# A change to a kernel

A Trainium2 kernel in raw Bass. Each change is traced through the code before it is run; then its result is given, and at the end why.

## The inputs

From the reference program:

~~~python
D_MODEL = 1024
BATCH = 1
SEQ = 128
DEPTH = 2
DEC_BATCH = 1
DEC_SEQ = 128
PAST_LEN = 128
GRID_W = 64
ROPE_THETA = 10000.0
NORM_EPS = 1e-6
Q_BLOCK = 128
RET_HEADS = 4
RET_QK_DIM = 64
RET_V_DIM = 64
RET_CHUNK = 128
DIFF_HEADS = 4
DIFF_QK_DIM = 32
DIFF_V_DIM = 2 * DIFF_QK_DIM
MLA_HEADS = 8
MLA_Q_LORA = 256
MLA_KV_LORA = 128
MLA_NOPE_DIM = 64
MLA_ROPE_DIM = 32
MLA_V_DIM = 64
RET_QK_W = RET_HEADS * RET_QK_DIM
RET_V_W = RET_HEADS * RET_V_DIM
DIFF_QK_W = DIFF_HEADS * 2 * DIFF_QK_DIM
DIFF_V_W = DIFF_HEADS * DIFF_V_DIM
MLA_V_W = MLA_HEADS * MLA_V_DIM
MIX_W = RET_V_W + DIFF_V_W + MLA_V_W
IN_SPLITS = (RET_QK_W, RET_QK_W, RET_V_W, RET_V_W, DIFF_QK_W, DIFF_QK_W, DIFF_V_W, MLA_Q_LORA, MLA_KV_LORA, MLA_ROPE_DIM)
IN_W = sum(IN_SPLITS)
N_EXPERTS = 64
TOP_K = 6
N_GROUPS = 8
TOPK_GROUPS = 4
EXPERT_FF = 256
SHARED_FF = 256
ROUTED_SCALE = 2.5
EXPERT_BLOCK = 128
kernel_name = 'hybrid_ret_diff_mla_moe_dit_step'
~~~

The reference program's inputs, by name, type and shape:

~~~text
x_prompt: float32 [1, 128, 1024]
x_sample: float32 [1, 128, 1024]
cache_diff_k: float32 [1, 2, 4, 128, 64]
cache_diff_v: float32 [1, 2, 4, 128, 64]
cache_mla_ckv: float32 [1, 2, 128, 128]
cache_mla_kpe: float32 [1, 2, 128, 32]
state_ret_fwd: float32 [1, 2, 4, 64, 64]
state_ret_bwd: float32 [1, 2, 4, 64, 64]
c: float32 [1, 1024]
c_ctx: float32 [1024]
w_ada: float32 [2, 1024, 6144]
b_ada: float32 [2, 6144]
norm_mix: float32 [2, 1024]
norm_ffn: float32 [2, 1024]
norm_final: float32 [1024]
w_in: float32 [2, 1024, 2208]
ret_decay_fwd: float32 [2, 4]
ret_decay_bwd: float32 [2, 4]
diff_lambda: float32 [2, 4, 32]
diff_subln: float32 [2, 64]
mla_q_norm: float32 [2, 256]
mla_w_uq: float32 [2, 256, 768]
mla_kv_norm: float32 [2, 128]
mla_w_ukv: float32 [2, 128, 1024]
w_out: float32 [2, 1024, 1024]
router_w: float32 [2, 1024, 64]
router_bias: float32 [2, 64]
exp_w_gate: float32 [2, 64, 1024, 256]
exp_w_up: float32 [2, 64, 1024, 256]
exp_w_down: float32 [2, 64, 256, 1024]
sh_w_gate: float32 [2, 1024, 256]
sh_w_up: float32 [2, 1024, 256]
sh_w_down: float32 [2, 256, 1024]
~~~

## The kernel

This version passes the check below. Parts that the changes do not touch are left out, as marked.

~~~python
import math
from contextlib import ExitStack
import numpy as np
import concourse.bass as bass
from concourse import mybir
F32 = mybir.dt.float32
BF16 = mybir.dt.bfloat16
I32 = mybir.dt.int32
U32 = mybir.dt.uint32
ALU = mybir.AluOpType
ACT = mybir.ActivationFunctionType
AX = mybir.AxisListType
P = 128
D = 1024
NC_ = D // P
G = 2
T = G * P
DEPTH = 2
# ... lines 19 to 21 left out
RET_H, RET_D = 4, 64
DIF_H, DIF_D, DIF_V = 4, 32, 64
MLA_H, MLA_N, MLA_R, MLA_V = 8, 64, 32, 64
MLA_QK = MLA_N + MLA_R
Q_LORA, KV_LORA = 256, 128
# ... lines 27 to 32 left out
FIXED = 4
TURNS = 10
QUAD_CAP, PAIR_CAP = 32, 64
ROUNDS = 2 + 2 * TURNS
PER_TURN = 6
UP_TURN, DOWN_TURN = 1, 2
ARENA = 18816
TAKEN, NEVER = 3.0e38, -3.0e38
def quad_at(m):
    return FIXED + PER_TURN * m
def pair_at(m):
    return FIXED + PER_TURN * m + 4
# ... lines 45 to 50 left out
def shape_constants():
# ... lines 52 to 82 left out
    first = np.maximum(FIXED - i, 0) * 1e6 + (P - i)
# ... lines 84 to 123 left out
def trunk(nc, t, out):
    ctx = ExitStack()
    with ctx:
# ... lines 127 to 130 left out
        RING = 4
# ... lines 132 to 134 left out
        xT = sb("xT", [P, NC_, T])
        xh = sb("xh", [P, 2, NC_, T])
        xn, hT = xh[:, 0], xh[:, 1]
        at = CO["order"] + P
# ... lines 139 to 158 left out
        small = sb("small", [P, 512])
        arena = sb("arena", [P, ARENA])
        flag_i = sb("flag_i", [1, DEPTH], I32)
        order_i = sb("order_i", [1, DEPTH, E], I32)
        at = [0]
# ... lines 164 to 167 left out
        def split(ap, *sizes):
            o, parts = 0, []
            for n in sizes:
                parts.append(ap[:, o:o + n])
                o += n
            return parts
# ... lines 174 to 196 left out
        a_q, a_k, a_s = split(dn[:, 1].rearrange("p j n -> p (j n)"), 2 * T, 2 * T, 8 * P)
# ... lines 198 to 200 left out
        a_v, a_x, a_kd, a_dm = split(dn[:, 2].rearrange("p j n -> p (j n)"), G * 256, 4 * P, 2 * 256, 4 * P)
# ... lines 202 to 205 left out
        prob = xn.rearrange("p c t -> p (c t)").rearrange("p (b n) -> p b n", b=2)
        mixT = xn
        at[0] = 0
        h_tok = carve(G * D).rearrange("p (g c t) -> p g c t", g=G, c=NC_)
        final_gain = carve(D)
# ... lines 211 to 215 left out
        yy = carve(D).rearrange("p (c t) -> p c t", c=NC_)
# ... lines 217 to 224 left out
        top8 = carve(G * 8).rearrange("p (g a) -> p g a", g=G)
        gleft = carve(G * 8).rearrange("p (g a) -> p g a", g=G)
        eleft = carve(G * E).rearrange("p (g e) -> p g e", g=G)
        hit = carve(1024)
        posu = carve(G * E).rearrange("p (g e) -> p g e", g=G)
# ... lines 230 to 235 stand in the diff
        turned_in = hit[0:E, 512:1024].rearrange("p (a t) -> p a t", a=4)
        pos = carve(G * E).rearrange("p (e g) -> p e g", g=G)
        wgt = carve(G * E).rearrange("p (e g) -> p e g", g=G)
        over_gated = carve(G * P).rearrange("p (g s) -> p g s", g=G)
# ... lines 240 to 244 left out
        fifth_dn = carve(2 * D).rearrange("p (j n) -> p j n", j=2)
        fourth_dn = carve(2 * D).rearrange("p (j n) -> p j n", j=2)
        PS = ctx.enter_context(nc.psum_tensor("PS", [P, 8, 512], F32))
        def C(name, w=P, parts=P):
            return cst[0:parts, CO[name]:CO[name] + w]
        def col(name, w=1):
            o = CO["cols"] + COL[name]
            return cst[:, o:o + w]
# ... lines 253 to 270 left out
        names = """const_in x_in small_in gain_in router_in router_done weights_used store_done
# ... lines 272 to 279 left out
            ret_s sT_ready ret_x cross_ready t_k ktok_ready d_rot d_roped uq qm_ready
            ret_o ret_sum ret_std ret_mixed kv_p kv_ready kpe_rot kpe_roped q_rot q_roped
            ukv_k km_a km_rows ukv_v vm_ready
            s_half s_ready nb_ready exp_done p_scaled dt_turned dt_out pt_turned pt_even pt_odd pv_done o_done dif_sum dif_std dif_normed
            t_mix mixT_a mixT_d wo_done x_bank
# ... lines 285 to 291 stand in the diff
               "w sel pe xg silu hid out y".split()} for l in range(DEPTH)]
        items = stream_items()
        number = {it: n for n, it in enumerate(items)}
        ends = [number[("shared", l, 0)] + 1 for l in range(DEPTH)]
        starts = [0] + ends[:-1]
        item_slot, expert_slot = {}, []
        for l in range(DEPTH):
            off = 0 if l == 0 else expert_slot[l - 1][1]
            for n in range(starts[l], ends[l]):
                item_slot[n] = (off + n - starts[l]) % RING
            expert_slot.append([(off + ends[l] - starts[l] + j) % RING for j in range(RING)])
        loaded_at, cum, fixed_at = {}, [0] * RING, []
        for l in range(DEPTH):
# ... lines 305 to 307 left out
            for j in range(RING - 1):
                cum[expert_slot[l][j]] += 32
            fixed_at.append([cum[expert_slot[l][j]] for j in range(RING - 1)])
        UQ, UKV = 2 * MLA_H * MLA_QK, MLA_H * (MLA_N + MLA_V)
        def w_ada_view(it):
            _, l, q = it
            third, quarter = divmod(q, 4)
            return t["w_ada"][l].rearrange("(p c) n -> p c n", c=NC_)[:, 2 * quarter:2 * quarter + 2,
                                                                      third * THIRD:(third + 1) * THIRD]
        items_ada = [("ada", n // 12, n % 12) for n in range(12 * DEPTH)]
        ada_flushed = (0, 4, 16)
        stores_in_layer = 6
        def ada_here(step, l, *places):
            for at in places:
                for n in ADA_AT[l].get(at, []):
                    step(n)
        PIECE_AT = {2: 1, 3: 2, 0: 3, 1: 4}
        def projected(eng, l, k, part):
            if part == 0:
# ... lines 327 to 332 left out
        def x_steps(k):
            return sum(len(steps_of(i)) for i in range(1, k + 1))
# ... lines 335 to 349 left out
        def unit_small(i, what):
            o = 340 + 16 * what + 8 * (i % 2)
            return small[:, o:o + maps_of(i)]
        def chain(eng, own):
            count = [0]
            def link(ins):
                count[0] += 1
                ins.then_inc(own, 1)
                eng.wait_ge(own, count[0])
            told = {}
            def settle(name):
                told[name] = told.get(name, 0) + 1
                eng.wait_ge(S[name], told[name])
# ... lines 363 to 369 left out
        def expert_in(sp, l, at):
            return sp.value_load(order_i[0:1, l, at], min_val=0, max_val=E - 1)
# ... lines 372 to 389 left out
        def _(sp):
# ... lines 391 to 402 left out
            def load_fixed(j, l):
                slot = expert_slot[l][j]
                for half in range(2):
                    sp.dma_start(gu_block(j, l, half), gate_or_up(l, j, half)).then_inc(gu_loaded[slot], 16)
            def load_fixed_dn(j, l):
                sp.dma_start(dn_block(j if j < RING - 1 else RING), down(l, j)).then_inc(S["fixed_dn_in"], 16)
            def load_quad(j, l, x, part):
                if part == 2:
                    sp.dma_start(dn_block(j), down(l, x)).then_inc(S["quad_dn_in"], 16)
                else:
                    sp.dma_start(gu_block(j, l, part), gate_or_up(l, x, part)
                                 ).then_inc(S["quad_up_in" if part else "quad_gate_in"], 16)
            def load_pair(j, l, x, part):
                if part == 2:
                    sp.dma_start(dn_block(j), down(l, x)).then_inc(S["pair_dn_in"], 16)
                else:
                    sp.dma_start(gu_block(j, l, part), gate_or_up(l, x, part)
                                 ).then_inc(S["pair_up_in" if part else "pair_gate_in"], 16)
            sp.dma_start(xT[:, :, :].rearrange("p c t -> p (c t)"), t["packed_x"]).then_inc(S["x_in"], 16)
            sp.dma_start(cst[:, :], t["packed_first"]).then_inc(S["const_in"], 16)
            for l in range(DEPTH):
                for n in range(starts[l], ends[l]):
# ... lines 425 to 427 left out
                    if n - starts[l] >= RING:
                        sp.wait_ge(S["weights_used"], n - RING + 1)
# ... lines 430 to 436 left out
                    elif it[0] == "w_in":
# ... lines 438 to 441 left out
                    elif it[0] == "w_out":
# ... lines 443 to 450 left out
                    elif it[0] == "mla":
# ... lines 452 to 454 left out
                    else:
                        for half, name in enumerate(("gate", "up")):
                            sp.dma_start(gu[:, slot, half * NC_ * FF:(half + 1) * NC_ * FF],
# ... lines 458 to 461 left out
                        sp.dma_start(dn[:, RING - 1].rearrange("p j n -> p (j n)"),
                                     t["sh_w_down"][l].rearrange("(p j) n -> p (j n)", j=2)
                                     ).then_inc(S["sh_dn_in"], 16)
                for j in range(RING - 1):
                    sp.wait_ge(S["weights_used"], ends[l] - RING + j + 1)
# ... lines 467 to 474 left out
                for half in range(2):
                    sp.dma_start(gu_block(RING, l, half), gate_or_up(l, FIXED - 1, half)).then_inc(S["last_fixed_in"], 16)
                load_fixed_dn(FIXED - 1, l)
                r0, used = ROUNDS * l, [S[n] for n in ("gate_done", "up_done", "down_done")]
                sp.wait_ge(S["order_ready"], l + 1)
                x3 = expert_in(sp, l, slice(quad_at(0) + 3, quad_at(0) + 4))
# ... lines 481 to 484 left out
                xf = expert_in(sp, l, slice(pair_at(0), pair_at(0) + 1))
                xs = [expert_in(sp, l, slice(quad_at(0) + j, quad_at(0) + j + 1)) for j in range(3)] + [x3]
                for part in range(3):
                    sp.wait_ge(used[part], r0 + 1)
                    for j in range(2):
                        load_quad(j, l, xs[j], part)
                sp.wait_ge(used[0], r0 + 2)
                load_quad(2, l, xs[2], 0)
                load_pair(RING, l, xf, 0)
                sp.wait_ge(used[1], r0 + 2)
                load_quad(2, l, xs[2], 1)
                load_pair(RING, l, xf, 1)
# ... lines 497 to 506 stand in the diff
                    for part in range(2):
                        for j in range(1, 4):
                            load_quad(j, l, xs[j], part)
                    sp.wait_ge(used[2], m * 2 + (r0 + 3))
                    load_pair(0, l, xl, 2)
                    for part in range(2):
                        sp.wait_ge(used[part], m * 2 + (r0 + 4))
                        load_quad(0, l, xs[0], part)
                    for j in range(1, 4):
# ... lines 516 to 528 stand in the diff
            for name in ("hid_ready",):
                pool.sem_inc(S[name], BEFORE)
            for o in ov:
                for name in ("pe", "xg", "hid", "y"):
                    pool.sem_inc(o[name], BEFORE)
            for l in range(DEPTH):
                if l > 0:
                    pool.wait_ge(S["x_bank"], x_steps(2 * l))
# ... lines 537 to 542 left out
        def _(act):
            link, settle = chain(act, S["act_own"])
# ... lines 545 to 548 left out
            settle("cond_ready")
            def ada(n):
# ... lines 551 to 555 left out
                A(rada[:, :], PS[:, 7, :], ACT.Copy).then_inc(S["ada_r"], 1)
                settle("ada_r")
            def norm(k):
                if k % 2:
                    A(small[:, 500:501], col("eps"), ACT.Sqrt)
                for b, cs in enumerate(steps_of(k)):
                    if k == 0:
                        act.wait_ge(S["x_in"], 16)
                    else:
                        act.wait_ge(S["x_bank"], x_steps(k - 1) + b + 1)
                    A(hT[:, cs[0]:cs[-1] + 1, :], xT[:, cs[0]:cs[-1] + 1, :], ACT.Square).then_inc(S["sq_ready"], len(cs))
                act.wait_ge(S["ss_ready"], k + 1)
                A(small[:, 0:T], PS[:, 5, 0:T], ACT.Sqrt, bias=col("eps"), scale=1.0 / D).then_inc(S["std_ready"], 1)
# ... lines 569 to 573 left out
                l, w = divmod(k, 2)
                act.wait_ge(S["amp_ready"], k + 1)
                for c in range(NC_):
                    act.wait_ge(S["xn_ready"], NC_ * k + c + 1)
                    A(hT[:, c, 0:P], xn[:, c, 0:P], ACT.Identity, scale=amp[:, w, c, 0:1],
                      bias=mod[:, l, 3 * w, c, 0:1]).then_inc(S["h_a"], 1)
            for l in range(DEPTH):
                U0 = UNITS * l
                def exps(i):
                    act.wait_ge(S["nb_ready"], U0 + i + 1)
                    w = 8 * P // maps_of(i)
                    for j in range(maps_of(i)):
                        ins = A(prob[:, i % 2, j * w:j * w + w], map_at(i, j), ACT.Exp,
                                bias=unit_small(i, NEG_MAX)[:, j:j + 1], scale=unit_scale(i),
                                accum_out=unit_small(i, SUM)[:, j:j + 1])
                    ins.then_inc(S["exp_done"], 1)
                def turned_maps(i):
                    act.wait_ge(S["dt_turned"], 3 * l + i + 1)
                    A(probT[:, i % 2, 0:4], PS[:, unit_bank(i), :].rearrange("p (t q) -> p t q", t=4),
                      ACT.Copy).then_inc(S["dt_out"], 1)
                def odd_half(i):
                    act.wait_ge(S["pt_turned"], 2 * (3 * l + i - 2))
                    A(probT[:, i % 2, 4:8], PS[:, unit_bank(i) + 1, :].rearrange("p (t q) -> p t q", t=4),
                      ACT.Copy).then_inc(S["pt_odd"], 1)
                def store(dst, src):
                    act.dma_start(dst, src).then_inc(S["store_done"], 16)
# ... lines 600 to 603 left out
                A(dqT, PS[:, 4, :].rearrange("p (c t) -> p c t", c=2), ACT.Copy).then_inc(S["dq_ready"], 1)
# ... lines 605 to 607 left out
                A(small[:, 300:302], small[:, 298:300], ACT.Exp).then_inc(S["decay_exps"], 1)
                def values_and_latent(g):
# ... lines 610 to 612 left out
                    A(cqn[:, g], PS[:, 4 + g, 256:512], ACT.Copy).then_inc(S["cq_raw"], 1)
# ... lines 614 to 624 left out
                A(small[:, 312:314], small[:, 310:312], ACT.Sqrt, bias=col("eps"),
                  scale=1.0 / KV_LORA).then_inc(S["latent_std"], 1)
# ... lines 627 to 630 left out
                A(cqT, PS[:, 5, :].rearrange("p (c t) -> p c t", c=2), ACT.Copy).then_inc(S["cqT_ready"], 1)
# ... lines 632 to 634 left out
                A(kpeT[0:MLA_QK, 0:3:2, :], PS[0:MLA_QK, 4, 2 * P:4 * P].rearrange("p (k t) -> p k t", k=2),
                  ACT.Copy).then_inc(S["ckvT_ready"], 1)
                def queries(b):
                    act.wait_ge(S["uq"], 4 * l + b + 1)
                    A(qmT[0:MLA_QK, 2 * b:2 * b + 2, :], PS[0:MLA_QK, 5 - b % 2, :].rearrange("p (h t) -> p h t", h=2),
                      ACT.Copy).then_inc(S["qm_ready"], 1)
# ... lines 641 to 650 left out
                for h in range(MLA_H):
# ... lines 652 to 654 left out
                    A(kmT[0:64, h], PS[at:at + 64, k_bank(h // 2), 0:3 * P].rearrange("p (k t) -> p k t", k=3),
                      ACT.Copy).then_inc(S["km_a"], 1)
                for k in range(3):
# ... lines 658 to 661 left out
                    A(vm[:, k], PS[:, 5 - k % 2, :], ACT.Copy).then_inc(S["vm_ready"], 1)
# ... lines 663 to 672 left out
                A(qT, PS[:, 5, :].rearrange("p (c t) -> p c t", c=2), ACT.Copy).then_inc(S["qk_ready"], 1)
# ... lines 674 to 676 left out
                A(kT, PS[:, 4, :].rearrange("p (c t) -> p c t", c=2), ACT.Copy,
                  scale=RET_D ** -0.5).then_inc(S["qk_ready"], 1)
# ... lines 679 to 682 left out
                A(small[:, 478:486], small[:, 470:478], ACT.Sqrt, bias=col("eps"),
                  scale=1.0 / DIF_V).then_inc(S["dif_std"], 1)
# ... lines 685 to 694 left out
                A(mixT[:, 2:4, :], PS[:, 3, :].rearrange("p (k t) -> p k t", k=2), ACT.Copy).then_inc(S["mixT_a"], 1)
                act.wait_ge(S["ret_sum"], l + 1)
                A(small[:, 328:336], small[:, 320:328], ACT.Sqrt, bias=col("eps"),
                  scale=1.0 / RET_D).then_inc(S["ret_std"], 1)
                act.wait_ge(S["kv_p"], l + 1)
                A(kv_out[0:64], PS[0:64, 4, :].rearrange("p (d h e) -> p d h e", d=2, h=4),
                  ACT.Copy).then_inc(S["kv_ready"], 1)
                act.wait_ge(S["kv_ready"], l + 1)
                for d, name in enumerate(("ret_fwd", "ret_bwd")):
# ... lines 704 to 710 left out
                if l == DEPTH - 1:
                    act.dma_start(final_gain, t["norm_final"].partition_broadcast(P)).then_inc(S["gain_in"], 16)
                for g in range(G):
                    act.wait_ge(S["t_h"], 2 * l + g + 1)
                    A(h_tok[:, g], PS[:, 2 * g:2 * g + 2, :].rearrange("p b (c t) -> p (b c) t", c=4), ACT.Copy
                      ).then_inc(S["h_tok_a"], 1)
                def results(n):
                    half = slice(64 * n, 64 * n + 64)
                    return A(yy[:, :, half], PS[:, 7 - n, :].rearrange("p (t c) -> p c t", c=NC_), ACT.Copy)
                act.wait_ge(S["counted"], l + 1)
                A(turned_in, PS[0:E, 7, :].rearrange("p (a t) -> p a t", a=4), ACT.Copy).then_inc(S["turned_masks"], 1)
                act.wait_ge(S["sh_gate"], l + 1)
                A(shs, PS[:, 5, :].rearrange("p (j t) -> p j t", j=2), ACT.Silu).then_inc(S["sh_silu"], 1)
                r0, g0 = ROUNDS * l, ROUNDS * l
                act.wait_ge(S["gathered"], 2 * g0 + 1)
                A(xg[:, 0:4], PS[:, 4, :].rearrange("p (c t) -> p c t", c=4), ACT.Copy).then_inc(S["xg_a"], 1)
                def hidden_and_results(m, u, last=False):
                    act.wait_ge(S["up_done"], m * 2 + (r0 + u + 1))
                    A(sact, PS[:, 5, 0:FF], ACT.Silu).then_inc(S["silu_ready"], 1)
                    if not last:
                        act.wait_ge(S["gathered"], m * 4 + (2 * (g0 + u + 1) + 1))
                        A(xg[:, 0:4], PS[:, 4, :].rearrange("p (c t) -> p c t", c=4), ACT.Copy).then_inc(S["xg_a"], 1)
                    for n in range(2):
                        act.wait_ge(S["down_a" if n == 0 else "down_done"], m * 2 + (r0 + u + 1))
                        results(n).then_inc(S["y_out"], 1)
                for u in range(2):
                    hidden_and_results(0, u)
                with act.Fori(0, TURNS - 1) as m:
                    for u in (2, 3):
                        hidden_and_results(m, u)
                hidden_and_results(TURNS - 1, 2)
                o = ov[l]
                with act.If(over_flag(act, l) > 0):
                    with act.Fori(0, E) as e:
                        for w in range(OW):
                            act.wait_ge(o["pe"], e * (PE_STEPS * OW) + (PE_STEPS * w + GATHERED))
                            A(over_xg[:, 0:4], PS[:, 4, :].rearrange("p (c t) -> p c t", c=4), ACT.Copy
                              ).then_inc(o["xg"], 1)
                            act.wait_ge(o["pe"], e * (PE_STEPS * OW) + (PE_STEPS * w + UPPED))
                            A(sact, PS[:, 5, 0:FF], ACT.Silu).then_inc(o["silu"], 1)
                            for n in range(2):
# ... lines 752 to 768 stand in the diff
            link, settle = chain(v, S["dve_own"])
            tt, ts, stt = v.tensor_tensor, v.tensor_scalar, v.scalar_tensor_tensor
            v.wait_ge(S["x_in"], 16)
            v.wait_ge(S["const_in"], 16)
            def ada(third):
                la, q = divmod(third, 3)
                v.wait_ge(S["ada_sel"], third + 1)
                tt(mod[:, la, 2 * q:2 * q + 2], PS[:, 6, 0:32].rearrange("p (s c g) -> p s c g", s=2, g=G),
                   bc(b_ada[:, la, 2 * q:2 * q + 2], 3, G), ALU.add).then_inc(S["ada_mod"], 1)
                settle("ada_mod")
# ... lines 779 to 783 left out
            def amplify(k):
                l, w = divmod(k, 2)
# ... lines 786 to 788 left out
                stt(amp[:, w], mod[:, l, 3 * w + 1], 1.0, bc(gains[:, 2 * w + l], 2, G), ALU.add,
                    ALU.mult).then_inc(S["amp_ready"], 1)
                settle("amp_ready")
            def norm(k):
                v.wait_ge(S["std_ready"], k + 1)
                link(v.reciprocal(small[:, 0:T], small[:, 0:T]))
                l, w = divmod(k, 2)
                def normed(c):
                    tt(xn[:, c], xT[:, c], small[:, 0:T], ALU.mult).then_inc(S["xn_ready"], 1)
                def modulated(c):
                    v.wait_ge(S["xn_ready"], NC_ * k + c + 1)
                    ts(hT[:, c, P:T], xn[:, c, P:T], amp[:, w, c, 1:2], mod[:, l, 3 * w, c, 1:2], ALU.mult,
# ... lines 801 to 814 left out
            for l in range(DEPTH):
                lam_init = lam_init_of(l)
                U0 = UNITS * l
                def negated_max(i):
# ... lines 819 to 825 left out
                    settle("nb_ready")
# ... lines 827 to 831 left out
                def scaled(i):
# ... lines 833 to 836 left out
                    tt(maps, maps, bc(unit_small(i, INV_SUM), 2, 8 * P // n), ALU.mult).then_inc(S["p_scaled"], 1)
# ... lines 838 to 874 left out
                def rope(dst_views, src, cos, sin, tmp, done):
                    link(tt(tmp, src, sin, ALU.mult))
                    link(tt(dst_views, dst_views, cos, ALU.mult))
                    tt(dst_views, dst_views, tmp, ALU.add).then_inc(S[done], 1)
# ... lines 879 to 886 left out
                v.tensor_reduce(small[:, 298:300], prod, AX.X, ALU.add).then_inc(S["decay_args"], 1)
# ... lines 888 to 902 left out
                tt(dkT[:, :, 2], dkT[:, :, 2], tmp[:, 2:4], ALU.add).then_inc(S["d_roped"], 1)
# ... lines 904 to 1016 left out
                v.wait_ge(S["store_done"], 16 * stores_in_layer * (l + 1))
                v.wait_ge(S["ada_mod"], ADA_BY[l])
                def add_squares(cs, last=False):
                    v.wait_ge(S["sq_ready"], NC_ * (2 * l + 1) + cs[-1] + 1)
# ... lines 1021 to 1027 left out
                for b, cs in enumerate(STEPS[0]):
# ... lines 1029 to 1037 left out
                    ins.then_inc(S["x_bank"], 1)
# ... lines 1039 to 1046 left out
                for g in range(G):
                    for a in range(GROUPS):
                        last = v.max(gtop[:, g, a], selv[:, g, 8 * a:8 * a + 8])
                link(last)
                link(tt(gsc, gtop[:, :, :, 0], gtop[:, :, :, 1], ALU.add))
                def take_top(src, k, dst):
                    for g in range(G):
                        last = v.max(top8[:, g], src[:, g])
                    link(last)
                    link(v.memset(top8[:, :, k:8], NEVER))
                    for g in range(G):
                        last = v.match_replace(dst[:, g], top8[:, g], src[:, g], TAKEN)
# ... lines 1059 to 1069 left out
                tt(score, score, bc(gsum[:, 2:4], 2, E), ALU.mult).then_inc(S["weighed"], 1)
# ... lines 1071 to 1079 left out
                r0, g0, s0_ = ROUNDS * l, ROUNDS * l, ROUNDS * l
# ... lines 1081 to 1116 left out
                def these(n, at):
                    return slice(G * at, G * (at + n))
                def turned_out():
                    return v.tensor_copy(turned_back, PS[:, 6, :])
                def hidden_and_choice(m, u, gate_next, choose_after, shared=False):
                    b = u % 2
                    v.wait_ge(S["silu_ready"], m * 2 + (r0 + u + 1))
                    tt(hh, sact, PS[:, 5, FF:2 * FF], ALU.mult).then_inc(S["hid_ready"], 1)
                    if shared:
                        v.wait_ge(S["sh_silu"], l + 1)
                        v.wait_ge(S["weights_used"], number[("shared", l, 0)] + 1)
                        tt(shh, shs, PS[:, 7, :].rearrange("p (j t) -> p j t", j=2), ALU.mult).then_inc(S["sh_h"], 1)
                    v.wait_ge(S["turned"], m * 2 + (r0 + u + 1))
# ... lines 1130 to 1138 left out
                hidden_and_choice(0, 0, (2, 2, True), (4, these(4, quad_at(0))))
                hidden_and_choice(0, 1, (4, these(4, quad_at(0))), (2, these(2, pair_at(0))))
                for m in range(DOWN_TURN + 1):
                    hidden_and_choice(m, 2, (2, these(2, pair_at(m))), (4, these(4, quad_at(m + 1))))
                    hidden_and_choice(m, 3, (4, these(4, quad_at(m + 1))), (2, these(2, pair_at(m + 1))),
                                      shared=(m == UP_TURN))
                with v.Fori(DOWN_TURN + 1, TURNS - 1) as m:
                    step = G * PER_TURN
                    hidden_and_choice(m, 2, (2, bass.ds(m * step + G * pair_at(0), 4)),
                                      (4, bass.ds(m * step + G * quad_at(1), 8)))
                    hidden_and_choice(m, 3, (4, bass.ds(m * step + G * quad_at(1), 8)),
                                      (2, bass.ds(m * step + G * pair_at(1), 4)))
                hidden_and_choice(TURNS - 1, 2, (2, these(2, pair_at(TURNS - 1))), None)
                o = ov[l]
                with v.If(over_flag(v, l) > 0):
                    with v.Fori(0, E) as e:
                        for w in range(OW):
                            v.wait_ge(o["pe"], e * (PE_STEPS * OW) + (PE_STEPS * w + BEFORE))
                            p_ap = pos.rearrange("p e g -> p (e g)")[:, bass.ds(e * 2, 2)]
                            w_ap = wgt.rearrange("p e g -> p (e g)")[:, bass.ds(e * 2, 2)]
                            cap = cst[:, bass.ds(e + (CO["cols"] + COL["cap"]), 1)]
                            ts(fl[:, 0:2], p_ap, cap, float(-P * w), ALU.subtract, ALU.add).then_inc(o["sel"], 1)
                            v.wait_ge(o["sel"], e * (3 * OW) + (3 * w + 1))
                            tt(onehot[0], bc(C("iota"), 1, G), bc(fl[:, 0:2], 2, P), ALU.is_equal).then_inc(o["sel"], 1)
                            v.wait_ge(o["sel"], e * (3 * OW) + (3 * w + 2))
                            tt(over_gated, onehot[0], bc(w_ap, 2, P), ALU.mult).then_inc(o["sel"], 1)
# ... lines 1165 to 1168 left out
                            tt(hh, sact, PS[:, 5, FF:2 * FF], ALU.mult).then_inc(o["hid"], 1)
                            v.wait_ge(o["pe"], e * (PE_STEPS * OW) + (PE_STEPS * w + TURNED))
                            turned_out().then_inc(o["out"], 1)
                hidden_and_choice(TURNS - 1, 3, None, None)
                for c in range(NC_):
                    if c % 2 == 0:
                        v.wait_ge(S["combined"], 4 * l + c // 2 + 1)
                    for g in range(G):
                        tk = slice(g * P, g * P + P)
                        ins = stt(xT[:, c, tk], PS[:, c // 2, (c % 2) * T + g * P:(c % 2) * T + g * P + P],
                                  mod[:, l, 5, c, g:g + 1], xT[:, c, tk], ALU.mult, ALU.add)
# ... lines 1180 to 1195 stand in the diff
            def turn(dst, src, parts=P):
                return pe.transpose(dst, src, ident[0:parts, 0:parts])
            pe.wait_ge(S["const_in"], 16)
            def piece(it):
                n = number[it]
                pe.wait_ge(gu_loaded[item_slot[n]], loaded_at[it])
                return gu[:, item_slot[n], :]
            def ada_select(third):
# ... lines 1204 to 1206 left out
                for c in range(4):
                    ins = mmul(PS[:, 6, 0:32].rearrange("p (j c g) -> p c j g", j=4, c=4)[:, c], rada[:, c * P:c * P + P],
                               col("sel", 8), start=True, stop=True)
                ins.then_inc(S["ada_sel"], 1)
            def ada(n, flush=False):
                w = piece(items_ada[n])
                third, quarter = divmod(n, 4)
# ... lines 1214 to 1225 left out
            def norm(k):
                for c in range(NC_):
                    if k % 2:
                        pe.wait_ge(S["sq_summed"], k // 2 + 1)
                        ins = mmul(PS[:, 5, 0:T], C("ones"), hT[:, 0], start=True, stop=True)
                        break
                    if any(c == cs[0] for cs in steps_of(k)):
                        pe.wait_ge(S["sq_ready"], NC_ * k + [cs[-1] for cs in steps_of(k) if c == cs[0]][0] + 1)
                    ins = mmul(PS[:, 5, 0:T], C("ones"), hT[:, c], start=(c == 0), stop=(c == NC_ - 1))
# ... lines 1235 to 1248 left out
            for l in range(DEPTH):
# ... lines 1250 to 1255 left out
                def tok(g):
                    return lambda k: hT[:, k, g * P:g * P + P]
# ... lines 1258 to 1263 left out
                def differential_scores(i, half):
# ... lines 1265 to 1276 left out
                    ins.then_inc(S["s_ready" if half else "s_half"], 1)
# ... lines 1278 to 1509 left out
                for c in range(NC_):
# ... lines 1511 to 1518 left out
                    elif c % 2 or c == NC_ - 2:
# ... lines 1520 to 1522 left out
                for k in range(NC_):
                    pe.wait_ge(S["h_a"], NC_ * (2 * l + 1) + k + 1)
                    pe.wait_ge(S["h_d"], NC_ * (2 * l + 1) + k + 1)
                    for g in range(G):
                        ins = mmul(PS[:, 4, g * E:g * E + E], hT[:, k, g * P:g * P + P], w_rt[:, k * E:k * E + E],
                                   start=(k == 0 and g == 0), stop=(k == NC_ - 1), skip_group_check=True)
                ins.then_inc(S["router_done"], 1)
                for g in range(G):
                    for c in range(NC_):
                        ins = turn(PS[:, 2 * g + c // 4, (c % 4) * P:(c % 4) * P + P], hT[:, c, g * P:g * P + P])
                    ins.then_inc(S["t_h"], 1)
                w = piece(("shared", l, 0)).rearrange("p (u k t j) -> p u k j t", u=2, k=NC_, j=2)
                def shared_part(bank, u, j, ks):
                    for k in ks:
                        ins = mmul(PS[:, bank, j * T:j * T + T], w[:, u, k, j], hT[:, k, :], start=(k == 0),
# ... lines 1538 to 1556 left out
                for a, x in enumerate((posu, score)):
                    for g in range(G):
                        ins = turn(PS[0:E, 7, (2 * a + g) * P:(2 * a + g + 1) * P], x[:, g])
                ins.then_inc(S["counted"], 1)
                shared_part(5, 0, 1, range(4, NC_)).then_inc(S["sh_gate"], 1)
                r0, g0 = ROUNDS * l, ROUNDS * l
                def gather(b, half):
                    for c in range(4 * half, 4 * half + 4):
                        for g in range(G):
# ... lines 1566 to 1573 stand in the diff
                            ins.then_inc(told, 1)
                    return ins
                def turn_pair(gated):
                    for j in range(2):
                        turn(PS[:, 6, j * P:j * P + P], hh.rearrange("p (t j) -> p j t", j=2)[:, j])
                    for g in range(G):
                        ins = turn(PS[:, 6, (2 + g) * P:(3 + g) * P], gated[:, g])
# ... lines 1581 to 1594 left out
                def shared_down():
                    pe.wait_ge(S["sh_dn_in"], 16 * (l + 1))
                    pe.wait_ge(S["sh_h"], l + 1)
                    wd = dn[:, RING - 1].rearrange("p j (c t) -> p j c t", c=NC_)
# ... lines 1599 to 1608 left out
                def expert_round(m, u, gus, dns, gates_in, ups_in, downs_in, last=False, between=None):
# ... lines 1610 to 1612 left out
                    pe.wait_ge(S["hid_ready"], m * 2 + (r0 + u + BEFORE))
                    for half, loads in enumerate((gates_in, ups_in)):
                        for loaded, count in loads:
                            pe.wait_ge(loaded, count)
                        for k in range(NC_):
                            for h, weights in enumerate(gus):
# ... lines 1619 to 1628 stand in the diff
                        between()
                    pe.wait_ge(S["hid_ready"], m * 2 + (r0 + u + 1 + BEFORE))
                    pe.wait_ge(S["gated_ready"], m * 2 + (g0 + u + 1))
                    turn_pair(gated).then_inc(S["turned"], 1)
                    if not last:
                        pe.wait_ge(S["xg_a"], m * 2 + (g0 + u + 2))
                        gather(1 - b, 1).then_inc(S["gathered"], 1)
                    pe.wait_ge(S["turn_out"], m * 2 + (r0 + u + 1))
# ... lines 1637 to 1639 left out
                    for n in range(2):
                        for j in range(2):
                            for h, weights in enumerate(dns):
# ... lines 1643 to 1646 left out
                own = [gate_up(j) for j in range(RING)]
                fixed_in = [(gu_loaded[expert_slot[l][j]], fixed_at[l][j]) for j in range(RING - 1)]
# ... lines 1649 to 1651 left out
                t0 = TURNS * l + 1
# ... lines 1653 to 1657 left out
                def pair(m, last=False, between=None):
                    expert_round(m, 3, ((block_of(fifth_gate), block_of(fifth_up)), own[0]), (fifth_dn, dn[:, 0]),
                                 [(S["pair_gate_in"], m * 32 + 32 * t0)], [(S["pair_up_in"], m * 32 + 32 * t0)],
                                 (S["pair_dn_in"], m * 32 + 32 * t0), last=last, between=between)
# ... lines 1662 to 1664 left out
                with pe.Fori(DOWN_TURN + 1, TURNS - 1) as m:
                    quad(m)
                    pair(m)
                quad(TURNS - 1)
                o = ov[l]
                with pe.If(over_flag(pe, l) > 0):
                    pe.wait_ge(S["xg_a"], ROUNDS * (l + 1))
                    pe.wait_ge(S["xg_b"], ROUNDS * (l + 1))
                    pe.wait_ge(S["y_out"], 2 * (r0 + ROUNDS - 1))
                    with pe.Fori(0, E) as e:
                        for w in range(OW):
                            pe.wait_ge(o["y"], e * (2 * OW) + (2 * w + BEFORE))
                            scatter()
# ... lines 1678 to 1694 left out
                                for j in range(2):
                                    ins = mmul(PS[:, 7 - n, :], hidT[:, j * P:j * P + P],
                                               dn[:, 1, j, 512 * n:512 * n + 512], start=(j == 0), stop=(j == 1))
                                ins.then_inc(o["pe"], 1)
                    pe.wait_ge(o["y"], 2 * OW * E + BEFORE)
# ... lines 1700 to 1711 stand in the diff
         ("mla_kpe", (1, DEPTH, P, MLA_R)), ("ret_fwd", (1, DEPTH, RET_H, RET_D, RET_D)),
         ("ret_bwd", (1, DEPTH, RET_H, RET_D, RET_D))]
PACKED = ("x_prompt", "x_sample", "c_ctx", "c", "b_ada", "norm_mix", "norm_ffn", "cache_diff_k", "cache_diff_v",
          "cache_mla_ckv", "cache_mla_kpe", "state_ret_fwd", "state_ret_bwd", "router_bias", "diff_subln", "mla_kv_norm",
          "mla_q_norm", "diff_lambda", "ret_decay_fwd", "ret_decay_bwd")
def laid_out(i):
# ... lines 1718 to 1722 left out
    first = [shape_constants(), by_partition(i["c_ctx"]), by_partition(i["c"]), by_partition(i["b_ada"]),
             by_partition(i["norm_mix"]), by_partition(i["norm_ffn"])]
    kpe = np.zeros((P, DEPTH, P), np.float32)
    kpe[MLA_N:MLA_QK] = i["cache_mla_kpe"][0].transpose(2, 0, 1)
    k = i["cache_diff_k"][0].reshape(DEPTH, 2, 2, P, 2 * DIF_D).transpose(2, 4, 0, 1, 3)
    states = np.stack([i[n][0].reshape(DEPTH, 2, 2, RET_D, RET_D) for n in ("state_ret_fwd", "state_ret_bwd")])
    rows = np.concatenate([i[n].reshape(DEPTH, -1) for n in ("router_bias", "diff_subln", "mla_kv_norm", "mla_q_norm",
# ... lines 1730 to 1738 left out
    named["packed_x"], named["packed_first"] = x, np.concatenate(first, axis=1)
# ... lines 1740 to 1755 left out
~~~

## The check

Each version is built for the chip and then run in the instruction-level simulator with its race detector on. The run must end, and the outputs must be finite and agree with the reference within bounds. A version can fail by a data race, a semaphore race, a deadlock, NaN or inf, wrong values, a read of memory that it has not written, or a refusal by the build. The simulator fills memory that was never written with NaN and refuses most reads of bytes that still belong to an earlier tile.

## Change 1, to the kernel above

~~~diff
--- before.py
+++ after.py
@@ -230,6 +230,8 @@
         gmask = carve(G * 8).rearrange("p (g a) -> p g a", g=G)
         mask = carve(G * E).rearrange("p (g e) -> p g e", g=G)
         gsum = carve(8)
+        y_tok = arena[:, 0:G * D].rearrange("p (g n) -> p g n", g=G)
+        y_gained = xn.rearrange("p c t -> p (c t)")[:, 0:D]
         key_row, above, chosen = (hit[0:E, E * n:E * n + E] for n in range(3))
         key_col, rank = hit[0:E, 3 * E:3 * E + 1], hit[0:E, 3 * E + 1:3 * E + 2]
         counts = hit[0:E, 3 * E + 2:3 * E + 4]
@@ -285,7 +287,7 @@
             sig_exp routed weighed tallied placed counted turned_masks ranked ordered sorted flag_ready t_h h_tok_a sh_gate sh_silu sh_h
             zeroed sel_ready gated_ready gathered xg_a xg_b silu_ready hid_ready turned turn_out down_a y_out
             combined
-            turned_y y_sq y_ms y_std y_done act_own dve_own""".split()
+            turned_y y_sq y_ms y_std y_rstd y_gained y_done act_own dve_own""".split()
         S = {n: sem(n) for n in names}
         gu_loaded = [sem(f"gu_loaded{j}") for j in range(RING)]
         ov = [{n: sem(f"over{l}_{n}") for n in
@@ -497,10 +499,10 @@
                 sp.wait_ge(used[2], r0 + 2)
                 load_quad(2, l, xs[2], 2)
                 load_pair(RING, l, xf, 2)
-                with sp.Fori(0, TURNS - 1) as m:
-                    xl = expert_in(sp, l, bass.ds(m * PER_TURN + (pair_at(0) + 1), 1))
-                    xs = [expert_in(sp, l, bass.ds(m * PER_TURN + (quad_at(1) + j), 1)) for j in range(4)]
-                    xf = expert_in(sp, l, bass.ds(m * PER_TURN + pair_at(1), 1))
+                def turn_loads(m, at, last=False):
+                    xl = expert_in(sp, l, at(pair_at(0) + 1))
+                    xs = [expert_in(sp, l, at(quad_at(1) + j)) for j in range(4)]
+                    xf = expert_in(sp, l, at(pair_at(1)))
                     for part in range(2):
                         sp.wait_ge(used[part], m * 2 + (r0 + 3))
                         load_pair(0, l, xl, part)
@@ -516,13 +518,22 @@
                         load_quad(j, l, xs[j], 2)
                     sp.wait_ge(used[2], m * 2 + (r0 + 4))
                     load_quad(0, l, xs[0], 2)
-                    for part in range(3):
+                    for part in range(2 if last else 3):
                         load_pair(RING, l, xf, part)
+                    return xf
+                with sp.Fori(0, TURNS - 2) as m:
+                    turn_loads(m, lambda x: bass.ds(m * PER_TURN + x, 1))
+                m = TURNS - 2
+                xf = turn_loads(m, lambda x: slice(m * PER_TURN + x, m * PER_TURN + x + 1), last=True)
                 xl = expert_in(sp, l, slice(pair_at(TURNS - 1) + 1, pair_at(TURNS - 1) + 2))
                 for part in range(3):
                     sp.wait_ge(used[part], r0 + ROUNDS - 1)
                     load_pair(0, l, xl, part)
+                    if part == 1:
+                        load_pair(RING, l, xf, 2)
                 over_loads(sp, l)
+            sp.wait_ge(S["y_done"], 2)
+            sp.dma_start(out["y_sample"][0], y_tok[:, 1]).then_inc(S["store_done"], 16)
         @block.gpsimd
         def _(pool):
             pool.memset(condw[:, :, :], 0.0).then_inc(S["zeroed"], 1)
@@ -752,17 +763,19 @@
                                 act.wait_ge(o["pe"], e * (PE_STEPS * OW) + (PE_STEPS * w + DOWNED + n))
                                 results(n).then_inc(o["y"], 1)
                 hidden_and_results(TURNS - 1, 3, last=True)
+            A(small[:, 500:501], col("eps"), ACT.Sqrt)
             for b in range(4):
-                g, half = divmod(b, 2)
+                half, g = divmod(b, 2)
                 act.wait_ge(S["turned_y"], b + 1)
-                A(hT[:, 2 * b:2 * b + 2, :].rearrange("p c t -> p (c t)"), PS[:, 4 + b, :], ACT.Square,
+                A(hT[:, 2 * b:2 * b + 2, :].rearrange("p c t -> p (c t)"), PS[:, 4 + 2 * g + half, :], ACT.Square,
                   accum_out=small[:, 2 * g + half:2 * g + half + 1]).then_inc(S["y_sq"], 1)
             act.wait_ge(S["y_ms"], 1)
             A(small[:, 6:8], small[:, 4:6], ACT.Sqrt, bias=col("eps"), scale=1.0 / D).then_inc(S["y_std"], 1)
-            y_tok = arena[:, 0:G * D].rearrange("p (g n) -> p g n", g=G)
-            for g, name in enumerate(("y_prompt", "y_sample")):
-                act.wait_ge(S["y_done"], g + 1)
-                act.dma_start(out[name][0], y_tok[:, g]).then_inc(S["store_done"], 16)
+            act.wait_ge(S["y_rstd"], 1)
+            act.wait_ge(S["y_gained"], 1)
+            A(y_tok[:, 0], y_gained, ACT.Copy, scale=small[:, 6:7]).then_inc(S["y_done"], 1)
+            settle("y_done")
+            act.dma_start(out["y_prompt"][0], y_tok[:, 0]).then_inc(S["store_done"], 16)
             act.wait_ge(S["store_done"], 16 * (stores_in_layer * DEPTH + 2))
         @block.vector
         def _(v):
@@ -1180,16 +1193,20 @@
                     if c % 2:
                         ins.then_inc(S["x_bank"], 1)
                         settle("x_bank")
+            def by_token(g):
+                return PS[:, 4 + 2 * g:6 + 2 * g, :].rearrange("p b n -> p (b n)").rearrange("p (c t) -> p t c", c=NC_)
+            gain = final_gain.rearrange("p (t c) -> p t c", c=NC_)
+            v.wait_ge(S["gain_in"], 16)
+            v.wait_ge(S["turned_y"], 4)
+            v.wait_ge(S["y_sq"], 3)
+            tt(y_gained.rearrange("p (t c) -> p t c", c=NC_), by_token(0), gain, ALU.mult).then_inc(S["y_gained"], 1)
             v.wait_ge(S["y_sq"], 4)
             tt(small[:, 4:6], small[:, 0:4:2], small[:, 1:4:2], ALU.add).then_inc(S["y_ms"], 1)
             v.wait_ge(S["y_std"], 1)
-            link(v.reciprocal(small[:, 6:8], small[:, 6:8]))
-            v.wait_ge(S["gain_in"], 16)
-            y_tok = arena[:, 0:G * D].rearrange("p (g n) -> p g n", g=G)
-            for g in range(G):
-                stt(y_tok[:, g].rearrange("p (t c) -> p c t", c=NC_),
-                    PS[:, 4 + 2 * g:6 + 2 * g, :].rearrange("p b (c t) -> p (b c) t", c=4), small[:, 6 + g:7 + g],
-                    final_gain.rearrange("p (t c) -> p c t", c=NC_), ALU.mult, ALU.mult).then_inc(S["y_done"], 1)
+            v.reciprocal(small[:, 6:8], small[:, 6:8]).then_inc(S["y_rstd"], 1)
+            settle("y_rstd")
+            stt(y_tok[:, 1].rearrange("p (t c) -> p t c", c=NC_), by_token(1), small[:, 7:8], gain, ALU.mult,
+                ALU.mult).then_inc(S["y_done"], 1)
         @block.tensor
         def _(pe):
             mmul = pe.matmul
@@ -1566,8 +1583,8 @@
                             ins = mmul(PS[:, 4, (c % 4) * P:(c % 4) * P + P], h_tok[:, g, c], onehot[b][:, g],
                                        start=(g == 0), stop=(g == 1))
                     return ins
-                def scatter(told=None, first=False):
-                    for c in range(NC_):
+                def scatter(told=None, first=False, cs=range(NC_)):
+                    for c in cs:
                         ins = mmul(PS[:, c // 2, (c % 2) * T:(c % 2) * T + T], yy[:, c], selT,
                                    start=(first and c % 2 == 0), stop=False, skip_group_check=True)
                         if told is not None and c % 2:
@@ -1619,10 +1636,15 @@
                                 ins = mmul(PS[w * h:w * h + w, 5, FF * half:FF * half + FF], xg[:, k, w * h:w * h + w],
                                            weights[half][:, k], start=(k == 0), stop=(k == NC_ - 1))
                         ins.then_inc(S["up_done" if half else "gate_done"], 1)
+                        if last and half == 0:
+                            pe.wait_ge(S["y_out"], m * 4 + 2 * (r0 + u))
+                            scatter(cs=range(5))
                     if not last:
                         pe.wait_ge(S["sel_ready"], m * 2 + (r0 + u + 2))
                         gather(1 - b, 0).then_inc(S["gathered"], 1)
-                    if u > 0:
+                    if last:
+                        scatter(cs=range(5, NC_))
+                    elif u > 0:
                         pe.wait_ge(S["y_out"], m * 4 + 2 * (r0 + u))
                         scatter(first=(u == 1))
                     if between is not None:
@@ -1700,12 +1722,12 @@
                 pair(TURNS - 1, last=True)
                 pe.wait_ge(S["y_out"], 2 * (r0 + ROUNDS))
                 scatter(told=S["combined"])
-            for g in range(G):
-                for c in range(NC_):
-                    if g == 0 and c % 2 == 0:
-                        pe.wait_ge(S["x_bank"], x_steps(2 * DEPTH - 1) + c // 2 + 1)
-                    ins = turn(PS[:, 4 + 2 * g + c // 4, (c % 4) * P:(c % 4) * P + P], xT[:, c, g * P:g * P + P])
-                    if c % 4 == 3:
+            for step in range(NC_ // 2):
+                pe.wait_ge(S["x_bank"], x_steps(2 * DEPTH - 1) + step + 1)
+                for g in range(G):
+                    for c in (2 * step, 2 * step + 1):
+                        ins = turn(PS[:, 4 + 2 * g + c // 4, (c % 4) * P:(c % 4) * P + P], xT[:, c, g * P:g * P + P])
+                    if step % 2:
                         ins.then_inc(S["turned_y"], 1)
 _OUTS = [("y_prompt", (1, P, D)), ("y_sample", (1, P, D)), ("diff_k", (1, DEPTH, DIF_H, P, 2 * DIF_D)),
          ("diff_v", (1, DEPTH, DIF_H, P, DIF_V)), ("mla_ckv", (1, DEPTH, P, KV_LORA)),
~~~

### Trace

1. The hunks, in order.
- Views: `y_tok` (arena words 0:2048) moves to shared scope, and new `y_gained` is the first 1024 words of `xn`.
- Names: semaphores `y_rstd` and `y_gained` are added.
- SP loop: the body becomes `turn_loads`, run for m = 0..7 in the loop and m = 8 outside it. At m = 8 the fifth block's down load is held back until part 1 of the final pair. SP also waits for `y_done` 2 and stores `y_sample`.
- ACT tail: an early Sqrt into `small[500]`, a new square order, waits on `y_rstd` and `y_gained`, a Copy into `y_tok[:, 0]`, `settle("y_done")`, and the `y_prompt` store.
- DVE tail: `y_gained` product from banks 4 and 5, sum of squares, reciprocal, and `y_tok[:, 1]` from banks 6 and 7.
- PE: `scatter` takes `cs`. The last round scatters c 0..4 after gate and 5..7 after up. The final transposes go step by step over both g.

2. SP loads. Are all turns covered? The old loop ran m = 0..8. The new one runs 0..7 and then `m = TURNS - 2` = 8. Waits at m = 8 are r0+19 and r0+20, as before. The fifth block's down load now follows the wait `used[1]` >= r0+21, and in SP program order it also follows `used[2]` >= r0+20. Pair 8 is round index 19, so count 20 means its down product has read `fifth_dn`. The overwrite is ordered.

3. Can `pair_dn_in` satisfy a wait with the wrong loads? Pair 8 waits for 32*(8 + t0). Its own two loads are the fifth block from turn 7 and block 0 from turn 8. The fifth block for pair 9 is issued only after pair 8's down. Pair 9 waits for 32*(9 + t0), which needs both remaining loads. Neither load waits on pair 9: the gates are counts of 21, and quad 9 is round index 20. No cycle arises. `xf` is returned by the m = 8 call and used straight after, so it names pair_at(9).

4. PE last round, u = 3, m = 9. `scatter(cs=range(5))` waits for `y_out` >= 36 + 2*(r0+3) = 2*(r0+21). ACT reaches that after the down products of round index 20, and before it waits for `up_done` of round 21. PE issued those downs earlier, so the new position cannot block. Is gate's increment on gate? `ins.then_inc(...)` stands before the scatter, so yes.

5. Does the split scatter disturb the sums? Chunks 0..4 go to banks 0, 1 and 2; chunks 5..7 to banks 2 and 3. All have `start=False`, so no bits are cleared there. Gate and up write bank 5. `yy` and `selT` change only after this round's down and turn, both behind the second part in PE order. In the overflow path PE has printed `pe.wait_ge(o["y"], 2 * OW * E + BEFORE)` before `pair(TURNS - 1, last=True)`, so the last overflow results have landed. The sum is unchanged.

6. Final transposes. Step 0 writes banks 4 and 6 for c = 0, 1. Step 1 writes c = 2, 3 there, and increments `turned_y` to 1 (bank 4) and 2 (bank 6). Steps 2 and 3 fill banks 5 and 7, giving 3 and 4. ACT with `half, g = divmod(b, 2)` reads 4 + 2g + half: b = 0 bank 4, b = 1 bank 6, b = 2 bank 5, b = 3 bank 7. While ACT reads 4 and 6, PE writes 5 and 7. The Trainium skill's "PSUM" page makes same bank and quadrant the collision rule, and these stay apart. The accumulator columns 2g + half are 0, 2, 1, 3, which the DVE sum pairs correctly.

7. DVE reads banks 4 and 5 after `turned_y` 4 and `y_sq` 3. Three squares cover banks 4, 6 and 5; the fourth reads bank 7. Apart again. The later read of banks 6 and 7 follows `y_sq` 4 and `y_std` 1. ACT reads no PSUM after its fourth square. The VectorE product has one PSUM tensor input and one SBUF tensor input, which is legal.

8. Values. `by_token` orders elements (t c) and `gain` is viewed the same way, so `y_gained` holds the natural order d = t*8 + c. The ACT Copy is straight and multiplies by `small[:, 6:7]`, the reciprocal for g = 0. `y_tok[:, 1]` uses column 7. Both are right in value. A per-partition scale on ScalarE is described by the skill; whether Copy takes one in this builder is not shown in the printed lines.

9. Who last used `y_gained`'s bytes? `xn` is read by the modulate steps of the last norm, whose `h_a` and `h_d` PE awaited before the router. The transposes that give `turned_y` come far later. `y_tok` shares words with `h_tok`, read by gathers that PE finished earlier. Left-out lines could alias more. The `small[500]` write has no reader.

10. Now `y_done`. Its incrementers are two:
- ACT: `A(y_tok[:, 0], ...).then_inc(S["y_done"], 1)`
- DVE: `stt(y_tok[:, 1]..., ...).then_inc(S["y_done"], 1)`

ACT then runs `settle("y_done")`. In ACT's chain `told` is private and starts at 0, so this is `wait_ge(y_done, 1)`. Which increment meets it? Both instructions start after `y_rstd` = 1: DVE after its own settle, ACT after its wait (`y_gained` was done earlier). Neither waits for the other. The value 1 can therefore come from either.

11. Does issue order on ACT close it? The store follows the Copy in ACT's stream, but issue is not completion. The settle exists to await completion before the DMA reads `y_tok[:, 0]`. If DVE's increment lands first, the DMA may start while ACT is still writing.

12. How close is the timing? The ACT Copy with one pointer operand over 1024 elements is about 0.28 + 0.85 µs by the "ScalarE: Activation LUTs" page. The DVE product from PSUM is 1024 elements at 0.96 GHz plus about 120 cycles, near 1.2 µs. They overlap nearly fully, so either may finish first. The ambiguity exists on every schedule even when ACT wins.

13. The other shared waits. SP waits for `y_done` 2, which needs both increments, so it is sound. `store_done` is now raised by SP too, but ACT's last wait is for 16*14, the full sum. DVE's earlier wait for 192 precedes its own `y_done` increment, so SP's store cannot reach it. `y_rstd` and `y_gained` have one incrementer each.

14. Weighing. Loads, scatter split, bank order and values hold as far as printed. The fault is ACT's wait for `y_done` 1, which two unordered increments can meet. The unordered read of `y_tok[:, 0]` by the store is its consequence. The first report expected is a semaphore race on `y_done`, with a data race on `y_tok[:, 0]` as the second possibility.

Verdict before the run: it fails with a semaphore race (chance of passing: 5 in 100).

### Result

The version failed with a semaphore race.

~~~text
SemaphoreRace: Activation (I-1761) waits for semaphore $229 y_done >= 1, which can be met by DVE (I-3208) (incremented it to 1) and also by Activation (I-1759) (incremented it to 2): on hardware the wait may pass after either.
~~~

## Trying a fix

Step 10 of the trace found it: Activation's I-1761 is `settle("y_done")`, waiting for 1. DVE's I-3208, the `y_tok[:, 1]` product, can supply it while Activation's I-1759, the Copy, comes second. The Copy needs its own count, so `y_done` keeps one incrementer.

~~~diff
--- before.py
+++ after.py
@@ -533,5 +533,5 @@
                         load_pair(RING, l, xf, 2)
                 over_loads(sp, l)
-            sp.wait_ge(S["y_done"], 2)
+            sp.wait_ge(S["y_done"], 1)
             sp.dma_start(out["y_sample"][0], y_tok[:, 1]).then_inc(S["store_done"], 16)
         @block.gpsimd
@@ -774,6 +774,5 @@
             act.wait_ge(S["y_rstd"], 1)
             act.wait_ge(S["y_gained"], 1)
-            A(y_tok[:, 0], y_gained, ACT.Copy, scale=small[:, 6:7]).then_inc(S["y_done"], 1)
-            settle("y_done")
+            link(A(y_tok[:, 0], y_gained, ACT.Copy, scale=small[:, 6:7]))
             act.dma_start(out["y_prompt"][0], y_tok[:, 0]).then_inc(S["store_done"], 16)
             act.wait_ge(S["store_done"], 16 * (stores_in_layer * DEPTH + 2))
~~~

`link` counts the Copy on `act_own`, so the `y_prompt` store follows the Copy alone. `y_done` reaches 1 from DVE alone, which is all that SP's `y_sample` store needs. The new risk is a left-out use of `act_own` that would upset its count, which is unlikely with one chain per engine. A second fault in the reordered tail or split scatter could still show, though the counts and banks recount cleanly. Chance of passing: 86 in 100.

The patched version passed the check.

The run confirms that the fault is gone and that nothing behind it fails the check; the patched version was not run on a chip. It is a cure: the `y_prompt` store follows the completed Copy, and SP's wait for 1 follows DVE's product. Both stores keep their engines, so nothing of the change is given up. The forecast guessed at left-out uses of `act_own`; the pass bears that guess out for this run.

## Why change 1 failed

A wait must not be open to two increments of which neither is ordered after the other or after the wait. Before the change DVE alone incremented `y_done`, once per g in its stream, and ACT waited for g + 1.

A chip could be harmed: the Trainium skill's DMA page has the issuing sequencer do any semaphore wait, and the DMA engines do not wait on semaphores. The store could send stale bytes; this is inferred.

The trace in hindsight. The trace's forecast was right, and for the real cause; steps 10 and 11 decided it. The counts recompute: `y_out` 2*(r0+21), 16*14 for `store_done`, accumulator columns 0, 2, 1, 3, and about 1.13 against 1.19 µs for the two writers. Step 9 rested partly on left-out lines for aliases of `xn` and the arena and for readers of `small[500]`, and step 8 left the Copy's pointer scale open. The patched version keeps those views and operands and passes, so in the simulator both doubts close. The data race named as second possibility was not reported; its cause goes with the shared count.

To carry over. When a result once produced by one engine is divided between two, list every incrementer of its completion semaphore, and check that each wait below the full total, such as a `settle` that counts only its own engine's increments, can be met only by the increments meant for it: this holds if every other increment is ordered after the wait or after the increments that the wait is meant to count.
